# A change to a kernel

A Trainium2 kernel in Tile. Each change is traced through the code before it is run; then its result is given, and at the end why.

## The inputs

From the reference program:

~~~python
D_MODEL = 2048
BATCH = 1
SEQ = 256
DEPTH = 2
GRID_W = 64
N_BRANCH = 4
BRANCH_W = D_MODEL // N_BRANCH
SHORT_CONV = 3
HEAD_DIM = 64
N_Q_HEADS = BRANCH_W // HEAD_DIM
N_KV_HEADS = 2
KV_W = N_KV_HEADS * HEAD_DIM
Q_BLOCK = 128
ROPE_THETA = 10000.0
RWKV_N = 64
RWKV_H = BRANCH_W // RWKV_N
DECAY_LORA = 96
ICLR_LORA = 96
LONG_CONV = 31
RMS_EPS = 1e-6
GN_EPS = 64e-5
LN_EPS = 1e-5
SPLIT_SIZES = (
    BRANCH_W, BRANCH_W, BRANCH_W, BRANCH_W,
    BRANCH_W, KV_W, KV_W, BRANCH_W,
    BRANCH_W, BRANCH_W, BRANCH_W, BRANCH_W,
    BRANCH_W, BRANCH_W, BRANCH_W,
    N_BRANCH * D_MODEL,
)
P_IN = 13 * BRANCH_W + 2 * KV_W + N_BRANCH * D_MODEL
kernel_name = "bidir_parallel_hybrid_conv_gqa_rwkv7_conformer"
_first_inputs = setup_inputs
_narrow_inputs = setup_inputs
~~~

The reference program's inputs, by name, type and shape:

~~~text
x: float32 [1, 256, 2048]
norm_g: float32 [2, 2048]
w_in: float32 [2, 2048, 15104]
b_gate: float32 [2, 4, 2048]
conv_a_w: float32 [2, 3, 512]
q_norm_g: float32 [2, 64]
k_norm_g: float32 [2, 64]
w0: float32 [2, 2, 512]
w_lora_a: float32 [2, 2, 2048, 96]
w_lora_b: float32 [2, 2, 96, 512]
a0: float32 [2, 2, 512]
a_lora_a: float32 [2, 2, 2048, 96]
a_lora_b: float32 [2, 2, 96, 512]
mu_rkv: float32 [2, 2, 3, 512]
k_k: float32 [2, 512]
k_a: float32 [2, 512]
r_k: float32 [2, 8, 64]
gn_g: float32 [2, 512]
gn_b: float32 [2, 512]
dw_w: float32 [2, 31, 512]
dw_b: float32 [2, 512]
ln_g: float32 [2, 512]
ln_b: float32 [2, 512]
w_branch: float32 [2, 4, 512, 2048]
w_out: float32 [2, 2048, 2048]
final_norm_g: float32 [2048]
~~~

## The kernel

This version passes the check below. Parts that the changes do not touch are left out, as marked.

~~~python
import math
from contextlib import ExitStack, contextmanager
import numpy as np
import concourse.bass as bass
import concourse.tile as tile
from concourse import mybir
from concourse._compat import with_exitstack
F32 = mybir.dt.float32
F32R = mybir.dt.float32r
AF = mybir.ActivationFunctionType
ALU = mybir.AluOpType
AX = mybir.AxisListType
PSUM = bass.MemoryType.PSUM
DRAM = bass.MemoryType.DRAM
P = 128
D = 2048
S = 256
DEPTH = 2
W = 512
KT = D // P
NT = W // P
CH = 64
NCH = S // CH
LORA = 96
DECAY = math.exp(-0.5)
PAR = {}
# ... lines 27 to 32 left out
NPAR = _n
CST = {}
# ... lines 35 to 40 left out
NCST = _n
NKEEP = CST["bdones"]
C_A, C_B, C_C, C_D = 0, 2048, 2048 + 1280, 2048 + 1280 + 2048
C_G = 13 * W + 256
# ... lines 45 to 52 left out
    def hp(base, i):
        return [base + i * 64 + j for j in range(64)] + [base + (i + 4) * 64 + j for j in range(64)]
# ... lines 55 to 68 left out
TILES = tile_order()
SP, DVE, ACT = mybir.EngineType.SP, mybir.EngineType.DVE, mybir.EngineType.Activation
BR_ORDER = (0, 1, 3, 2)
def stream_order():
    t = lambda *names: [("B",) + x[:2] for n in names for x in TILES if x[0] in n]
    m = lambda br: [("M", br, g) for g in range(8)]
    return ([("L", j, 0) for j in range(3)] + t(("c_k", "c_r", "c_v"), ("k", "v"),
                                                ("q", "b_z", "a_cg", "a_x", "a_bg", "a_z"), ("d_gate", "d_val"))
            + [x for y in zip(m(0), m(1)) for x in y] + t(("d_z",)) + m(3) + t(("c_z",)) + m(2) + [("O", 0, g) for g in range(8)])
STREAM = stream_order()
NCHUNK = sum({"L": 2, "B": 2, "M": 5, "O": 4}[x[0]] for x in STREAM)
class Arena:
    U = 32
    def __init__(self, ap, words):
        self.ap, self.n = ap, words // self.U
        self.when = np.zeros(self.n)
        self.used = np.zeros(self.n, bool)
        self.live = {}
        self.peak = 0
    def get(self, words, keep=False, take=True, now=0.0):
        m = -(-words // self.U)
        best = None
# ... lines 91 to 115 left out
    def free(self):
        return int((~self.used).sum()) * self.U
    def put(self, j, m, when):
        self.used[j:j + m] = False
        self.when[j:j + m] = when
class Side:
    def __init__(self, gen, at, lead):
        self.gen, self.at, self.lead, self.alive = gen, at, lead, True
        self.due = self.want = self.net = 0
        self.purse = self
class Engine:
    def __init__(self, k, name):
        self.k, self.name, self.real = k, name, getattr(k.tc.nc, name)
# ... lines 129 to 163 left out
    def __init__(self, k):
        for n in ("tensor", "vector", "scalar", "gpsimd", "sync"):
            setattr(self, n, Engine(k, n))
class Kern:
    AHEAD = 3
    FAR = 1
    INFL = 1.05
    RAW = 9
    BUSY = 1.2
    SLACK = 0.4
    OVER = 1.5
    MM = -1.0
    RUN = 1056
    MC = -0.7
    PM = -1.5
    LN = -3.6
    LEAD = 1.7
    TWAIT = 24.0
    XSTEP = 1.0
    PARTS = 1
    LATE = 3.0
    LEAD_A = 2.0
    LEAD_B = 1.8
    LEAD_D = 1.0
    TAP = 1.0
    DMA = 2.5
    SLABS = 9
    ARENA = (32 + 474 + 32 + 8 - 8 + 16 - 64 + 128 + 16 + 6 - 88 - 16 - 8 - 16 - 32 * FAR - 32 * PARTS - 16) * 32
    def __init__(self, ctx, tc, io):
        self.tc, self.io = tc, io
        self.now = self.due = self.landed = 0.0
        self.clk = {"vector": 0.0, "scalar": 0.0}
        self.ring = [0.0] * 4
        self.rushing = False
        self.next = dict(self.clk)
        self.nc = Clocked(self)
        pool = lambda name, space=None: ctx.enter_context(
            tc.tile_pool(name=name, bufs=1, space=space) if space else tc.tile_pool(name=name, bufs=1))
        self.cst = pool("cst")
        self.wp = pool("wp")
# ... lines 204 to 208 left out
        self.cur = None
        self.arena = Arena(self.cst.tile([P, self.ARENA], F32, name="arena"), self.ARENA)
    def a(self, shape, keep=False):
        words = int(np.prod(shape[1:]))
        if self.cur is None:
            t = self.now
            while not self.arena.get(words, keep, False) and self.now < t + 50:
                self.now += 0.2
                self.pump()
        j, m = self.arena.get(words, keep, now=self.now)
        purse = self.cur.purse if self.cur else None
        if purse:
            purse.net += m * Arena.U
        ap = self.arena.ap[:, j * Arena.U:j * Arena.U + words]
        if len(shape) > 2:
            names = "abcd"[:len(shape) - 1]
            ap = ap.rearrange(f"p ({' '.join(names)}) -> p {' '.join(names)}",
                              **{k: v for k, v in zip(names, shape[1:])})
        self.arena.live[id(ap)] = (ap, m, purse, j)
        return ap
    def room(self, words):
        e = self.cur
        e.want, e.net = 0, 0
        while (self.arena.free() < words + 640 + sum(max(0, x.want - x.net) for x in self.side)
               or not self.arena.get(min(words, self.RUN), take=False)):
            yield 0.4
        e.want = words
    def f(self, *aps):
        for ap in aps:
            _, m, purse, j = self.arena.live.pop(id(ap))
            self.arena.put(j, m, max(self.now, self.due, self.landed + 3.0, *self.clk.values()) + self.OVER)
            if purse:
                purse.net -= m * Arena.U
    def slab(self, shape, dt=F32):
        self.n += 1
        return self.sp.tile(shape, dt, tag="slab", bufs=self.SLABS, name=f"slab_{self.n}")
    def scratch(self, shape):
        self.n += 1
        return self.dr.tile(shape, F32, name=f"scratch_{self.n}")
    def a1(self):
        return self.a([P, S])
    def psum(self, tag, bufs):
        self.n += 1
        return self.ps.tile([P, 512], F32, tag=tag, bufs=bufs, name=f"{tag}_{self.n}")
    def pside(self):
        self.ring = self.ring[1:] + [self.now + 1.5]
        return self.psum("sd", 4)
    def add(self, gen, lead=None):
        e = Side(gen, self.now, lead or self.LEAD)
        if self.cur:
            e.purse = self.cur.purse
        self.side.append(e)
        return e
    @contextmanager
    def rush(self):
        self.rushing = True
        with self.tc.high_priority():
            yield
        self.rushing = False
    def step(self, e):
        self.due = max(self.now, e.due)
        self.landed = 0.0
        self.cur = e
        c = next(e.gen, None)
        self.cur = None
        e.due = max(self.due, self.landed)
        if c is None:
            e.alive = False
            self.side.remove(e)
        else:
            e.at = self.now + c if c > 0 else e.due - c if c < 0 else e.due + self.SLACK
    def pump(self):
        for e in list(self.side):
            if e.at <= self.now and max(self.clk.values()) - self.now < e.lead and self.ring[-3] <= self.now:
                self.step(e)
    def drain(self, e):
        t = self.now
        e.lead = max(e.lead, self.LATE)
        while e.alive:
            if self.now > t + 300:
                raise RuntimeError(f"{e.gen.__name__} is stuck: {self.arena.free()} words free, "
                                   f"{[(x.gen.__name__, x.want, x.net, x.at) for x in self.side]}")
            self.now += 0.2
            self.pump()
    def consts(self):
        nc = self.nc
        self.c = self.cst.tile([P, NKEEP], F32, name="consts")
# ... lines 296 to 301 left out
        for l in range(DEPTH):
            t = self.cst.tile([P, NPAR], F32, name=f"par{l}")
            self.par.append(t)
        e = self.cst.tile([P, 4], F32, name="eps")
        for i, v in enumerate((1e-6, 64e-5, 1e-5)):
            nc.gpsimd.memset(e[:, i:i + 1], v)
        self.e_rms, self.e_gn, self.e_ln = (e[:, i:i + 1] for i in range(3))
        def zeros(name, shape):
            t = self.cst.tile(shape, F32, name=name)
            nc.gpsimd.memset(t, 0.0)
            return t
# ... lines 313 to 317 left out
        self.rd = self.cst.tile([P, NT, NCH, CH], F32, name="rd")
    def pc(self, name, i=0):
        o = PAR[name] + i
        return self.par[self.l][:, o:o + 1]
    def stream(self):
        for l in range(DEPTH):
            for j in range(NCHUNK):
                yield self.io["w"][l, j]
    def wtile(self, tag, bufs, dt=F32):
        self.n += 1
        return self.wp.tile([P, 1024], dt, tag=tag, bufs=bufs, name=f"{tag}_{self.n}")
    def load(self):
        src = next(self.src, None)
        if src is None:
            return False
        raw = self.wtile("raw", 3 + self.FAR)
        with self.tc.high_priority():
            self.nc.sync.dma_start(raw, src)
        self.raws.append(raw)
        return True
# ... lines 338 to 343 left out
        raw = self.raws.pop(0)
        hi = self.wtile("hi", 3, F32R)
# ... lines 346 to 351 left out
    def low(self, w):
        if w[1] is None:
            w[1] = self.wtile("lo", 2, F32R)
            with self.tc.high_priority():
                self.nc.vector.tensor_tensor(w[1], w[2], w[0].bitcast(F32), ALU.subtract)
    def chunk(self):
        while len(self.ready) < self.AHEAD and self.fetch():
            pass
        w = self.ready.pop(0)
        self.low(w)
        if self.ready:
            self.low(self.ready[0])
        return w[:2]
    def passes(self, o, w, xs, first, last):
        nc = self.nc
        hi, lo = w
        for i, (c, x) in enumerate(xs):
            nc.tensor.matmul(o, hi[:, c * P:(c + 1) * P], x[:, 0, :], start=first and i == 0, stop=False)
            nc.tensor.matmul(o, hi[:, c * P:(c + 1) * P], x[:, 1, :], start=False, stop=False)
            self.pump()
        for i, (c, x) in enumerate(xs):
            nc.tensor.matmul(o, lo[:, c * P:(c + 1) * P], x[:, 0, :], start=False, stop=last and i == len(xs) - 1)
            self.pump()
    def wide(self, o, w, xs, first, last):
        nc = self.nc
        hi, lo = w
        for i, (c, x) in enumerate(xs):
            nc.tensor.matmul(o, hi[:, c * P:(c + 1) * P], x, start=first and i == 0, stop=False)
            self.pump()
        for i, (c, x) in enumerate(xs):
            nc.tensor.matmul(o[:, 0], lo[:, c * P:(c + 1) * P], x[:, 0, :], start=False, stop=last and i == len(xs) - 1)
            self.pump()
    def tile_b(self, src):
        self.tiles += 1
        o = self.psum(*(("mb", 1) if self.tiles == 4 else ("mg", 3))).rearrange("p (a t) -> p a t", a=2)
        for j in range(2):
            w = self.chunk()
            self.wide(o, w, [(k % 8, src[k // 4][:, k % 4]) for k in range(j * 8, j * 8 + 8)], j == 0, j == 1)
        return o
    def tile_branch(self, y):
        ps = self.psum("mb", 1)
        w = self.chunk()
        for j in range(2):
            self.passes(ps[:, j * S:(j + 1) * S], w, [(j * NT + k, y[:, k]) for k in range(NT)], True, True)
        return ps.rearrange("p (j t) -> p j t", j=2)
    def whole(self, out, ps):
        nc = self.nc
        with self.tc.high_priority():
            nc.scalar.activation(out, ps[:, 1], AF.Copy)
            nc.vector.tensor_tensor(out, ps[:, 0], out, ALU.add)
        return out
    def operand(self):
        return self.slab([P, 4, 2, S], F32R)
    def split(self, hi, lo, src, scale=1.0):
        nc = self.nc
        nc.scalar.activation(hi, src, AF.Copy, scale=scale)
        nc.vector.scalar_tensor_tensor(lo, src, scale, hi.bitcast(F32), ALU.mult, ALU.subtract)
    def new_rstd(self, sums):
        self.rbc = self.a([P, S], True)
        self.rsqrt(sums, 1.0 / D, self.e_rms, self.rbc)
    def first_x(self):
        nc = self.nc
        self.l = 0
        self.rstd = None
        self.xT = [self.operand() for _ in range(4)]
        self.xs = [self.a([P, 4, S], True) for _ in range(4)]
        with self.tc.high_priority(), self.tc.manual_schedule(engines={SP, ACT, DVE}):
            nc.scalar.dma_start(self.par[0], self.io["par"][0])
            nc.scalar.preload_act_table_set("natural_log")
            raw, hi, lo = self.wtile("raw", 3 + self.FAR), self.wtile("hi", 3, F32R), self.wtile("lo", 2, F32R)
# ... lines 422 to 459 left out
            self.f(sq)
    def late_rstd(self, sq):
        yield 5.0
        sums = self.pside()[:, :S]
        self.nc.tensor.matmul(sums, self.ones, sq[:, 0], start=True, stop=True)
        self.new_rstd(sums)
        self.f(sq)
# ... lines 467 to 475 left out
                    nc.vector.scalar_tensor_tensor(t[:, i], x[:, j + i], self.pc("norm_g", self.hk + i), self.rbc,
                                                   ALU.mult, ALU.mult)
# ... lines 478 to 484 left out
    def evac(self, out, ps):
        self.whole(out, ps)
        if self.raw and self.rstd:
            self.drain(self.rstd)
        if self.raw:
            self.nc.vector.tensor_tensor(out, out, self.rbc, ALU.mult)
    def silu2(self, z):
        nc = self.nc
        s, y = self.a([P, S], True), self.a1()
        self.whole(y, z)
        nc.scalar.activation(s, y, AF.Tanh, scale=0.5)
        nc.vector.scalar_tensor_tensor(s, s, 1.0, y, ALU.add, ALU.mult)
        self.f(y)
        return s
    def finish(self, ys, i, y):
        self.split(ys[:, i, 0, :], ys[:, i, 1, :], y)
    def rsqrt(self, ps, scale, eps, out, made=None):
        nc = self.nc
        def after(i, prev, kind):
            self.tc.add_manual_dep(i.ins, prev.ins.name, mybir.DependencyInfo(kind, mybir.DependencyReason.DATA),
                                   reason="tables")
            return i
        sync, order = mybir.DependencyClass.Sync, mybir.DependencyClass.NoSync
        with self.tc.high_priority():
            if made:
                i = after(nc.scalar.preload_act_table_set("natural_log"), made, sync)
            ln = nc.scalar.activation(out, ps, AF.Ln, scale=scale, bias=eps)
            if made:
                after(ln, i, order)
            i = after(nc.scalar.preload_act_table_set("exp_and_others"), ln, order)
            after(nc.scalar.activation(out, out, AF.Exp, scale=-0.5), i, order)
    def branch_a(self, ys, i, u, bg, z):
        nc = self.nc
        yield from self.room(256)
# ... lines 519 to 524 left out
        yield 0.9
        nc.vector.tensor_tensor(y, y, bg, ALU.mult)
        nc.vector.tensor_tensor(y, y, z, ALU.mult)
        self.finish(ys, i, y)
        self.f(bg, z, y)
        yield 1.1
    def parts(self, x):
        self.n += 1
        n = int(np.prod(x.shape[1:]))
        t = self.wp.tile([P, 2, 512], F32R, tag="part", bufs=self.PARTS, name=f"part_{self.n}")
        hi, lo = t[:, 0, :n], t[:, 1, :n]
        view = lambda a: a.rearrange("p (a t) -> p a t", a=x.shape[1]) if len(x.shape) > 2 else a
        self.nc.scalar.activation(view(hi), x, AF.Copy)
        self.nc.vector.tensor_tensor(view(lo), x, view(hi).bitcast(F32), ALU.subtract)
        return hi, lo
    def exact(self, ps, stationary, parts):
        hi, lo = parts
        self.nc.tensor.matmul(ps, stationary, hi, start=True, stop=False)
        return self.nc.tensor.matmul(ps, stationary, lo, start=False, stop=True)
    def head_rstd(self, x):
        nc = self.nc
        out = self.a1()
        nc.scalar.activation(out, x, AF.Square)
        parts = self.parts(out)
        yield self.PM
        ps = self.pside()[:, :S]
        self.rsqrt(ps, 1.0 / 64, self.e_rms, out, self.exact(ps, self.bdr, parts))
        yield 0
        return out
    def norm_rope(self, x, rs, g, dst):
        nc = self.nc
        xn = self.a1()
        nc.vector.scalar_tensor_tensor(xn, x, g, rs, ALU.mult, ALU.mult)
        t = self.a1()
        nc.vector.tensor_tensor(t, xn, self.cos, ALU.mult)
        parts = self.parts(xn)
        yield self.PM
        ps = self.pside()
        self.exact(ps[:, :S], self.permr, parts)
        nc.vector.tensor_tensor(xn, ps[:, :S], self.sin, ALU.mult)
        for sl, d in dst:
            nc.vector.tensor_tensor(d, t[sl], xn[sl], ALU.add)
        self.f(t, xn)
        yield self.MM
    def branch_b(self, k, v, qz):
        nc = self.nc
        lo, hi = slice(0, 64), slice(64, 128)
        rs = yield from self.head_rstd(k)
        kz = self.kz
# ... lines 574 to 581 left out
        for i in range(NT):
            while len(qz) <= i:
                yield 0.5
            q, bz = qz[i]
            if i == 0:
                ys = self.ys[1] = self.operand()
            yield from self.room(2900)
            rs = yield from self.head_rstd(q)
            qr = self.a1()
            yield from self.norm_rope(q, rs, self.pc("qg"), [(slice(0, P), qr)])
            self.f(q, rs)
            pt = self.a([P, 2, 2, S])
            pes = []
# ... lines 595 to 634 left out
        self.f(vt)
    def conv_d(self, acc, i, u):
        nc = self.nc
        w = lambda j: self.pc("dw_w", j * NT + i)
        a = acc[:, i]
        nc.vector.tensor_scalar(a, u[:, 0:S], w(0), self.dwb2[:, i:i + 1], ALU.mult, ALU.add)
        for j in range(1, 31):
            nc.vector.scalar_tensor_tensor(a, u[:, j:j + S], w(j), a, ALU.mult, ALU.add)
            yield self.TAP
        self.f(u)
    def branch_d(self, acc, convs, dz):
        nc = self.nc
        for i in range(NT):
            while len(convs) <= i:
                yield 0.5
            yield from convs[i]
        while self.merged < 1:
            yield 0.5
        ys = self.ys[3] = self.operand()
        yield 0
        sq = self.a([P, NT, S])
        nc.vector.tensor_tensor(sq[:, 0:2], acc[:, 0:2], acc[:, 2:4], ALU.add)
        nc.vector.tensor_tensor(sq[:, 0], sq[:, 0], sq[:, 1], ALU.add)
        yield self.LN
        ps = self.pside()
        nc.tensor.matmul(ps[:, :S], self.ones, sq[:, 0], start=True, stop=True)
        for i in range(NT):
            nc.vector.scalar_tensor_tensor(acc[:, i], ps[:, :S], -1.0 / W, acc[:, i], ALU.mult, ALU.add)
            nc.scalar.activation(sq[:, i], acc[:, i], AF.Square)
        nc.vector.tensor_tensor(sq[:, 0:2], sq[:, 0:2], sq[:, 2:4], ALU.add)
        nc.vector.tensor_tensor(sq[:, 0], sq[:, 0], sq[:, 1], ALU.add)
        yield self.MM
        ps = self.pside()
        made = nc.tensor.matmul(ps[:, :S], self.ones, sq[:, 0], start=True, stop=True)
        self.f(sq)
        rs = self.a1()
        self.rsqrt(ps[:, :S], 0.25 / W, self.e_ln, rs, made)
        yield 0
        for i in range(NT):
            while len(dz) <= i:
                yield 0.5
            x = self.a1()
            nc.vector.scalar_tensor_tensor(x, acc[:, i], 0.5, rs, ALU.mult, ALU.mult)
            nc.scalar.activation(x, x, AF.Identity, scale=self.pc("ln_g", i), bias=self.pc("ln_b", i))
            t = self.a1()
            nc.scalar.activation(t, x, AF.Tanh, scale=0.5)
            yield 0
            nc.vector.scalar_tensor_tensor(x, t, 1.0, x, ALU.add, ALU.mult)
# ... lines 683 to 688 left out
    def rwkv(self, rkv, tl, cz):
        nc = self.nc
        lo, hi = slice(0, 64), slice(64, 128)
# ... lines 692 to 694 left out
        for d in range(2):
            kb = self.slab([P, NT, NCH, 2, CH])
            rd = self.rd
            dend = self.a([P, NT, NCH], True)
            gs = self.slab([P, NT, NCH, P])
            av2 = self.slab([P, 2, NT, S])
            al, vv = av2[:, 0], av2[:, 1]
            scr = self.scratch([P, NT * NCH, CH])
            flip = lambda x: x[:, ::-1] if d else x
            for p0 in range(0, NT, 2):
                pp = slice(p0, p0 + 2)
                v5 = lambda x: x.rearrange("p a (c t) -> p a c t", c=NCH)
                while self.cv < p0 + 1:
                    yield 0.5
                yield from self.room(3300)
                lbs = []
                for i in range(2):
                    lb = self.a([P, 2, P])
                    nc.gpsimd.dma_start(lb[:LORA], self.io["lorab"][l, d, :, :, (p0 + i) * P:(p0 + i + 1) * P])
                    lbs.append(lb)
                yield 0.3
                r2, k2 = self.a([P, 2, S]), self.a([P, 2, S])
                v2 = vv[:, pp]
                for i in range(2):
                    df = self.a([P, 3, S])
                    for j in range(3):
                        u = rkv[j][:, p0 + i]
                        prv = u[:, S + 1:1:-1] if d else u[:, 0:S]
                        nc.scalar.activation(df[:, j], prv, AF.Copy, scale=self.pc("mu", (d * 3 + j) * NT + p0 + i))
                    yield 0
# ... lines 725 to 733 left out
                for i in range(2):
                    nc.scalar.activation(rs[:, i], k2[:, i], AF.Square, scale=self.pc("k_k", p0 + i))
                yield 0
                for i in range(2):
                    p, lb = p0 + i, lbs[i]
                    ps = self.pside()
                    for j in range(2):
                        nc.tensor.matmul(ps[:, j * S:(j + 1) * S], lb[:LORA, j], tl[j][d][:LORA], start=True, stop=True)
                    self.f(lb)
                    nc.scalar.activation(flip(sg[:, i]), ps[:, :S], AF.Tanh, scale=0.5, bias=self.w0h[:, d * NT + p:d * NT + p + 1])
                    nc.scalar.activation(flip(ai[:, i]), ps[:, S:], AF.Tanh, scale=0.5, bias=self.a0h[:, d * NT + p:d * NT + p + 1])
                    yield 0.8
                parts = self.parts(rs)
                yield self.PM
                ps = self.pside()
                self.exact(ps, self.bdr, parts)
                made = nc.vector.tensor_scalar(rs, ps.rearrange("p (a t) -> p a t", a=2), 1e-24, None, ALU.max)
                self.rsqrt(rs, 1.0, 0.0, rs, made)
                yield 0.8
                nc.vector.tensor_scalar(sg, sg, 0.5, 0.5, ALU.mult, ALU.add)
                for i in range(2):
                    nc.vector.tensor_tensor_scan(sg[:, i], self.scan, sg[:, i], 0.0, ALU.mult, ALU.add)
                pi = self.a([P, 2, NCH, CH + 1])
                nc.vector.memset(pi[:, :, :, 0:1], 1.0)
                nc.scalar.activation(pi[:, :, :, 1:], v5(sg), AF.Exp, scale=-DECAY)
                pv = sg
                nc.scalar.activation(pv, sg, AF.Exp, scale=DECAY)
                yield 1.0
                for i in range(2):
                    nc.vector.scalar_tensor_tensor(rs[:, i], k2[:, i], self.pc("k_k", p0 + i), rs[:, i], ALU.mult, ALU.mult)
                yield 0.6
                nc.vector.scalar_tensor_tensor(v5(al[:, pp]), v5(rs), -1.0, pi[:, :, :, :CH], ALU.mult, ALU.mult)
                nc.vector.scalar_tensor_tensor(rs, ai, 1.0, rs, ALU.add, ALU.mult)
                yield 1.0
# ... lines 768 to 776 left out
                yield 1.0
                nc.vector.tensor_tensor(rd[:, pp], v5(r2), pi[:, :, :, 1:], ALU.mult)
                for i in range(2):
                    nc.vector.scalar_tensor_tensor(r2[:, i], r2[:, i], self.pc("r_k", p0 + i), ai[:, i], ALU.mult, ALU.mult)
                self.f(ai)
                yield 1.0
                nc.scalar.activation(dend[:, pp], pi[:, :, :, CH], AF.Copy)
                self.f(pi)
                yield 0
                parts = self.parts(r2)
                yield self.PM
                ps = self.pside()
                self.exact(ps, self.bdr, parts)
                ps2 = ps.rearrange("p (a t) -> p a t", a=2)
                if d == 0:
                    nc.vector.tensor_tensor(ysum[:, pp], ps2, v2, ALU.mult)
                else:
                    nc.vector.tensor_tensor(r2, ps2, v2, ALU.mult)
                    nc.vector.tensor_tensor(ysum[:, pp], ysum[:, pp], r2[:, :, ::-1], ALU.add)
                self.f(r2)
                for p in (p0, p0 + 1):
# ... lines 798 to 806 left out
                    nc.vector.tensor_tensor(gs[:, p, :, 0:CH], ps4[:, :, 0:CH],
                                            self.mlow[:, None, :].to_broadcast([P, NCH, CH]), ALU.mult)
                    nc.scalar.activation(gs[:, p, :, CH:], ps4[:, :, CH:], AF.Copy)
                    nc.gpsimd.dma_start(scr[:, p * NCH:(p + 1) * NCH], gs[:, p, :, CH:])
                    yield 0.8
            self.f(tl[0][d], tl[1][d])
            if d == 1:
                self.f(*rkv)
            self.cur.want = 0
            yield 4.0
            yield from self.room(2400)
            mb = self.a([P, 32, 32])
            for h in range(2):
                for b in range(2):
                    q0, r0 = (h * 2 + b) * 16, h * 64 + b * 32
                    nc.gpsimd.dma_start(mb[q0:q0 + 16], scr[r0:r0 + 32, :, b * 32:b * 32 + 32].rearrange("r n c -> n r c"))
            xi = self.a([P, 32, 32])
# ... lines 824 to 836 left out
            nc.vector.tensor_copy(xt[:64], xi[:64].rearrange("p r c -> p c r"))
            scr2 = self.scratch([2, 64, 32, 32])
            nc.gpsimd.dma_start(scr2[0], xi[:64])
            nc.gpsimd.dma_start(scr2[1], xt[:64])
            self.f(xi, xt)
            self.cur.want = 0
            yield from self.room(4300)
            bd = self.bd
            ready = []
            self.add(self.inverses(bd, gs, scr2, ready))
            out = []
            pre = self.add(self.chunks(0, out, bd, al, vv, kb, gs, rd))
            for p in range(NT):
# ... lines 850 to 856 left out
                for half in range(2):
# ... lines 858 to 865 left out
                    def mm2(lhs, rhs, c0=0):
                        ps = self.pside()
                        for c in range(c0, 2):
                            a, b = cols[c]
                            self.blocks(ps[:, a:b], lhs(c), rhs[:, a:b], True, True)
                        return ps
# ... lines 872 to 886 left out
                    for c in range(2):
# ... lines 888 to 902 left out
                        if b - a == P:
                            ps = self.pside()
                            nc.tensor.transpose(ps[:, :P], bs, self.ident)
                            s0 = self.a([P, P])
                            with self.rush():
                                nc.scalar.activation(s0, ps[:, :P], AF.Copy, scale=dend[:, p, 2 * half + c:2 * half + c + 1])
                            yield 0
                    self.f(hs, ls)
                if p % 2 == 0:
                    continue
                sq = self.a([P, 2, S])
                nc.scalar.activation(sq, y2, AF.Square)
                parts = self.parts(sq)
                yield self.PM
                ps = self.pside()
                made = self.exact(ps, self.bdr, parts)
                self.rsqrt(ps.rearrange("p (a t) -> p a t", a=2), 1.0 / 64, self.e_gn, sq, made)
                yield 0
                nc.vector.tensor_tensor(y2, y2, sq, ALU.mult)
                self.f(sq)
                yield 0.6
                for i in range(2):
                    nc.vector.scalar_tensor_tensor(ysum[:, p - 1 + i], flip(y2[:, i]), self.pc("gn_g", p - 1 + i),
                                                   ysum[:, p - 1 + i], ALU.mult, ALU.add)
                self.f(y2)
# ... lines 928 to 932 left out
        ys = self.operand()
# ... lines 934 to 941 left out
        self.ys[2] = ys
    def blocks(self, o, w, x, start, stop):
        self.nc.tensor.matmul(o, w, x, start=start, stop=stop)
    def inverses(self, bd, gs, scr, ready):
        nc = self.nc
        xt = bd["X"][0]
        for h in range(2):
            q0 = h * 32 + 16
            nc.gpsimd.dma_start(xt[h * 64 + 32:h * 64 + 64], scr[1, q0:q0 + 16].rearrange("n r c -> r n c"))
        for h in range(2):
            for b in range(2):
                q0, r0 = (h * 2 + b) * 16, h * 64 + b * 32
                nc.gpsimd.dma_start(bd["T"][0][r0:r0 + 32, :, r0:r0 + 32], scr[0, q0:q0 + 16].rearrange("n r c -> r n c"))
        yield self.TWAIT
        t = bd["T"][0]
        n = NT * NCH
        w1 = self.a([P, n, 32])
        ps = self.pside().rearrange("p (c n) -> p c n", c=n)
        for c in range(n):
            for h in range(2):
                hs = slice(h * 64, h * 64 + 64)
                nc.tensor.matmul(ps[h * 64:h * 64 + 32, c], gs[hs, c // NCH, c % NCH, CH:CH + 32], xt[hs, c], start=True, stop=True)
        for h in range(2):
            nc.scalar.activation(w1[h * 64:h * 64 + 32], ps[h * 64:h * 64 + 32], AF.Copy)
        yield self.MC
        ps = self.pside().rearrange("p (c n) -> p c n", c=n)
        for c in range(n):
            for h in range(2):
                ks = slice(h * 64, h * 64 + 32)
                nc.tensor.matmul(ps[h * 64:h * 64 + 32, c], w1[ks, c], t[ks, c, h * 64:h * 64 + 32], start=True, stop=True)
        self.f(w1)
        for h in range(2):
            nc.scalar.activation(t[h * 64 + 32:h * 64 + 64, :, h * 64:h * 64 + 32], ps[h * 64:h * 64 + 32], AF.Copy)
        yield self.MC
        ready.extend(range(NT))
        yield 0
    def chunks(self, n, out, bd, al, vv, kb, gs, rd):
        nc = self.nc
        lo, hi = slice(0, 64), slice(64, 128)
# ... lines 981 to 1005 left out
        nc.tensor.transpose(ps4[:, 3], al[:, p, ts], self.ident)
        for h, (dst, cols) in enumerate(((lo, slice(0, CH)), (hi, slice(CH, P)))):
            for j, src in enumerate((hi, lo)):
                nc.scalar.activation(ex[dst, j, :, CH:], ps4[src, 0:2, cols], AF.Copy)
            for c, src in enumerate((lo, hi)):
                nc.scalar.activation(ex[dst, 2:4, c, cols], ps4[src, 2:4, cols], AF.Copy)
            if h == 0:
                yield 0.6
        out.append((ex, mk, w))
        yield self.PM
    def layer(self, l):
        nc, io = self.nc, self.io
        self.l = l
        par = lambda n, w: self.par[l][:, PAR[n]:PAR[n] + w]
        self.n += 1
        dv = self.cst.tile([P, 24 + 8 + 8 + 4 + 4 + 4], F32, name=f"derived{l}")
        self.omu, self.w0h, self.a0h, self.kah, self.dwb2, self.gnb2 = (
            dv[:, a:b] for a, b in ((0, 24), (24, 32), (32, 40), (40, 44), (44, 48), (48, 52)))
        bg = self.cst.tile([P, 4 * KT], F32, name=f"b_gate{l}")
        nc.vector.tensor_scalar(bg, par("b_gate", 4 * KT), 0.5, None, ALU.mult)
        self.bgh, self.fng = bg, par("fng", KT)
        nc.vector.tensor_scalar(self.omu, par("mu", 24), -1.0, 1.0, ALU.mult, ALU.add)
        for o, n, w, f in ((self.w0h, "w0", 8, 0.5), (self.a0h, "a0", 8, 0.5), (self.kah, "k_a", 4, 0.5),
                           (self.dwb2, "dw_b", 4, 2.0), (self.gnb2, "gn_b", 4, 2.0)):
            nc.vector.tensor_scalar(o, par(n, w), f, None, ALU.mult)
        lt = [self.a([P, S], True) for _ in range(4)]
        tl = [[lt[0], lt[1]], [lt[3], lt[2]]]
        rkv = [self.a([P, NT, S + 2], True) for _ in range(3)]
        for u in rkv:
            nc.vector.memset(u[:, :, 0:1], 0.0)
            nc.vector.memset(u[:, :, S + 1:S + 2], 0.0)
        if l == 0:
            t = self.a([P, 2, P])
            nc.sync.dma_start(t, io["cst"][:, NKEEP:].rearrange("p (a n) -> p a n", a=2))
            rounded = self.cst.tile([P, 2, P], F32R, name="rounded")
            nc.scalar.activation(rounded, t, AF.Copy)
            self.f(t)
            self.bdr, self.permr = rounded[:, 0], rounded[:, 1]
        self.ys = [None] * 4
        self.merged = 0
        got = {}
        gens = [[] for _ in range(4)]
        acc = [None] * 8
        mT = []
        self.raw, self.hk = True, 0
        h = [self.operand() for _ in range(4)]
        norm = self.add(self.normalise(h))
        for n, (kind, a, i) in enumerate(STREAM):
            if n == self.RAW:
                self.drain(norm)
                self.f(self.rbc)
                self.raw, self.xT = False, h
            if kind == "L":
                ps = self.tile_b(self.xT)
                self.evac(lt[a], ps)
                nc.gpsimd.dma_start(lt[3][a * (P - LORA):(a + 1) * (P - LORA)], lt[a][LORA:])
                if a < 2:
                    nc.scalar.activation(lt[a][:LORA], lt[a][:LORA], AF.Tanh)
            elif kind == "B":
                self.tile_in(a, i, self.tile_b(self.xT), got, gens, rkv, tl)
            elif kind == "M":
                self.merge(l, a, i, acc, mT, gens[a])
                self.merged += i == 7
        self.project(l, mT)
# ... lines 1070 to 1118 left out
    def merge(self, l, br, g, acc, mT, gens):
        nc = self.nc
        first, last = br == BR_ORDER[0], br == BR_ORDER[-1]
        z = self.a([P, 2, S])
        for j in range(2):
            o = br * KT + 2 * g + j
            self.whole(z[:, j], self.tile_b(self.xT))
            nc.scalar.activation(z[:, j], z[:, j], AF.Tanh, scale=0.5, bias=self.bgh[:, o:o + 1])
        for e in gens:
            self.drain(e)
        psb = self.tile_branch(self.ys[br])
        if first:
            acc[g] = self.a([P, 2, S], True)
        with self.tc.high_priority():
            nc.vector.scalar_tensor_tensor(acc[g] if first else z, z, 1.0, psb, ALU.add, ALU.mult)
        if not first:
            nc.vector.tensor_tensor(acc[g], acc[g], z, ALU.add)
        self.f(z)
        if last:
            if g % 2 == 0:
                mT.append(self.operand())
            m, j = mT[-1], g % 2 * 2
            with self.tc.high_priority():
                self.split(m[:, j:j + 2, 0, :], m[:, j:j + 2, 1, :], acc[g], 0.25)
            self.f(acc[g])
    def project(self, l, mT):
        nc, io = self.nc, self.io
        last = l == DEPTH - 1
        src = io["xT"] if l == 0 else self.x1
        if not last:
            self.x1 = self.dr.tile([P, KT, S], F32, name=f"x{l}")
            self.l = l + 1
        xT, xs, sq = [], [], None
        for g in range(8):
            kk = slice(2 * g, 2 * g + 2)
# ... lines 1154 to 1167 left out
            elif not last:
                for j in range(2):
                    ps = self.tile_b(mT)
                    for i in range(2):
                        nc.vector.tensor_tensor(xr[:, j], ps[:, i], xr[:, j], ALU.add)
                nc.scalar.activation(s, xr, AF.Square)
                nc.vector.tensor_tensor(sq, sq, s, ALU.add)
                nc.vector.tensor_tensor(sq[:, 0], sq[:, 0], sq[:, 1], ALU.add)
                self.tc.keep_in_program_order(nc.scalar.preload_act_table_set("natural_log"))
                self.f(s)
                self.rstd = self.add(self.late_rstd(sq), 99.0)
            else:
                nc.vector.tensor_tensor(sq[:, 0], sq[:, 0], sq[:, 1], ALU.add)
                self.tc.keep_in_program_order(nc.scalar.preload_act_table_set("sqrt_and_others"))
                sums = self.pside()[:, :S]
                for j in range(2):
                    ps = self.tile_b(mT)
                    for i in (1, 0):
                        nc.vector.tensor_tensor(xr[:, j], ps[:, i], xr[:, j], ALU.add)
                    nc.scalar.activation(s[:, j], xr[:, j], AF.Square)
                    if j == 0:
                        nc.tensor.matmul(sums, self.ones, sq[:, 0], start=True, stop=False)
                for j in range(2):
                    nc.tensor.matmul(sums, self.ones, s[:, j], start=False, stop=j == 1)
                self.f(s)
            xs.append(xr)
            if last:
                for j in range(2):
                    nc.scalar.activation(xr[:, j], xr[:, j], AF.Copy, scale=self.fng[:, 2 * g + j:2 * g + j + 1])
                continue
            nc.sync.dma_start(self.x1[:, kk], xr)
            if g % 2 == 0:
                xT.append(self.operand())
            for j in range(2):
                k = 2 * g + j
                self.split(xT[-1][:, k % 4, 0, :], xT[-1][:, k % 4, 1, :], xr[:, j], self.pc("norm_g", k))
        self.xT, self.xs = xT, xs
        if not last:
            return
        self.rbc = self.a([P, S], True)
        nc.scalar.activation(self.rbc, sums, AF.Sqrt, scale=1.0 / D, bias=self.e_rms)
        nc.vector.reciprocal(self.rbc, self.rbc)
        self.f(sq)
        for g in range(8):
            n = 2 if g < 7 else 1
            for j in range(0, 2, n):
                k = slice(j, j + n)
                nc.vector.tensor_tensor(xs[g][:, k], xs[g][:, k], self.rbc[:, None, :].to_broadcast([P, n, S]), ALU.mult)
                (nc.sync if (g + j) % 2 else nc.scalar).dma_start(io["out"][:, 2 * g + j:2 * g + j + n], xs[g][:, k])
    def run(self):
        self.src = self.stream()
        self.ready, self.raws = [], []
        self.tiles = 0
        self.consts()
        self.first_x()
        with self.tc.manual_schedule(engines={mybir.EngineType.PE}):
            for l in range(DEPTH):
                self.layer(l)
@with_exitstack
def build(ctx: ExitStack, tc: tile.TileContext, io):
    Kern(ctx, tc, io).run()
def constants():
    c = np.zeros((P, NCST), np.float32)
    def put(name, a):
        c[:, CST[name]:CST[name] + a.shape[1]] = a
# ... lines 1233 to 1259 left out
def pack(inp):
# ... lines 1261 to 1263 left out
    def put(l, name, a):
        a = a.reshape(-1, P)
        par[l, :, PAR[name]:PAR[name] + a.shape[0]] = a.T
# ... lines 1267 to 1281 left out
    def tiles(mat):
        n = mat.shape[1] // P
        return mat.reshape(2, 8, P, n, P).transpose(3, 0, 2, 1, 4).reshape(2 * n, P, 1024)
    for l in range(DEPTH):
        n = 0
        wl, al = f["w_lora_a"][l], f["a_lora_a"][l]
        R = P - LORA
# ... lines 1289 to 1318 left out
def kernel(**inputs):
# ... lines 1320 to 1324 left out
    io = {k: nc.dram_tensor(k, v.shape, mybir.dt.from_np(v.dtype), kind="ExternalInput").ap() for k, v in arrays.items()}
    io["out"] = nc.dram_tensor("out_0_dram", (P, KT, S), F32, kind="ExternalOutput").ap()
# ... lines 1327 to 1332 left out
~~~

## The check

Each version is built for the chip and then run in the instruction-level simulator with its race detector on. The run must end, and the outputs must be finite and agree with the reference within bounds. A version can fail by a data race, a semaphore race, a deadlock, NaN or inf, wrong values, a read of memory that it has not written, or a refusal by the build. The simulator fills memory that was never written with NaN and refuses most reads of bytes that still belong to an earlier tile. Tile gives a tile its slot at its first write; tiles of one tag take their slots in the order in which the code first writes them, while other ready work may be reordered; a deadlock over slots is found when the kernel is built.

## Change 1, to the kernel above

~~~diff
--- before.py
+++ after.py
@@ -1,5 +1,5 @@
 import math
-from contextlib import ExitStack, contextmanager
+from contextlib import ExitStack, contextmanager, nullcontext
 import numpy as np
 import concourse.bass as bass
 import concourse.tile as tile
@@ -176,6 +176,7 @@
     RUN = 1056
     MC = -0.7
     PM = -1.5
+    HP = -2.5
     LN = -3.6
     LEAD = 1.7
     TWAIT = 24.0
@@ -184,7 +185,7 @@
     LATE = 3.0
     LEAD_A = 2.0
     LEAD_B = 1.8
-    LEAD_D = 1.0
+    LEAD_D = 1.4
     TAP = 1.0
     DMA = 2.5
     SLABS = 9
@@ -194,7 +195,7 @@
         self.now = self.due = self.landed = 0.0
         self.clk = {"vector": 0.0, "scalar": 0.0}
         self.ring = [0.0] * 4
-        self.rushing = False
+        self.rushing = self.held = False
         self.next = dict(self.clk)
         self.nc = Clocked(self)
         pool = lambda name, space=None: ctx.enter_context(
@@ -528,6 +529,10 @@
         self.finish(ys, i, y)
         self.f(bg, z, y)
         yield 1.1
+    def alone(self):
+        while self.held:
+            yield 0.2
+        self.held = True
     def parts(self, x):
         self.n += 1
         n = int(np.prod(x.shape[1:]))
@@ -539,14 +544,16 @@
         return hi, lo
     def exact(self, ps, stationary, parts):
         hi, lo = parts
+        self.held = False
         self.nc.tensor.matmul(ps, stationary, hi, start=True, stop=False)
         return self.nc.tensor.matmul(ps, stationary, lo, start=False, stop=True)
     def head_rstd(self, x):
         nc = self.nc
         out = self.a1()
         nc.scalar.activation(out, x, AF.Square)
+        yield from self.alone()
         parts = self.parts(out)
-        yield self.PM
+        yield 2 * self.HP
         ps = self.pside()[:, :S]
         self.rsqrt(ps, 1.0 / 64, self.e_rms, out, self.exact(ps, self.bdr, parts))
         yield 0
@@ -557,8 +564,9 @@
         nc.vector.scalar_tensor_tensor(xn, x, g, rs, ALU.mult, ALU.mult)
         t = self.a1()
         nc.vector.tensor_tensor(t, xn, self.cos, ALU.mult)
+        yield from self.alone()
         parts = self.parts(xn)
-        yield self.PM
+        yield self.HP
         ps = self.pside()
         self.exact(ps[:, :S], self.permr, parts)
         nc.vector.tensor_tensor(xn, ps[:, :S], self.sin, ALU.mult)
@@ -585,7 +593,7 @@
             q, bz = qz[i]
             if i == 0:
                 ys = self.ys[1] = self.operand()
-            yield from self.room(2900)
+            yield from self.room(2400)
             rs = yield from self.head_rstd(q)
             qr = self.a1()
             yield from self.norm_rope(q, rs, self.pc("qg"), [(slice(0, P), qr)])
@@ -648,27 +656,30 @@
             while len(convs) <= i:
                 yield 0.5
             yield from convs[i]
-        while self.merged < 1:
+        while not self.lull:
             yield 0.5
-        ys = self.ys[3] = self.operand()
-        yield 0
-        sq = self.a([P, NT, S])
+        yield from self.room(800)
+        sq = self.a([P, 2, S])
         nc.vector.tensor_tensor(sq[:, 0:2], acc[:, 0:2], acc[:, 2:4], ALU.add)
         nc.vector.tensor_tensor(sq[:, 0], sq[:, 0], sq[:, 1], ALU.add)
-        yield self.LN
+        yield 2 * self.LN
         ps = self.pside()
         nc.tensor.matmul(ps[:, :S], self.ones, sq[:, 0], start=True, stop=True)
         for i in range(NT):
             nc.vector.scalar_tensor_tensor(acc[:, i], ps[:, :S], -1.0 / W, acc[:, i], ALU.mult, ALU.add)
-            nc.scalar.activation(sq[:, i], acc[:, i], AF.Square)
-        nc.vector.tensor_tensor(sq[:, 0:2], sq[:, 0:2], sq[:, 2:4], ALU.add)
-        nc.vector.tensor_tensor(sq[:, 0], sq[:, 0], sq[:, 1], ALU.add)
-        yield self.MM
+            nc.scalar.activation(sq[:, int(i > 0)], acc[:, i], AF.Square)
+            if i:
+                nc.vector.tensor_tensor(sq[:, 0], sq[:, 0], sq[:, 1], ALU.add)
+        yield self.LN
         ps = self.pside()
         made = nc.tensor.matmul(ps[:, :S], self.ones, sq[:, 0], start=True, stop=True)
         self.f(sq)
         rs = self.a1()
         self.rsqrt(ps[:, :S], 0.25 / W, self.e_ln, rs, made)
+        while self.merged < 1:
+            yield 0.5
+        ys = self.ys[3] = self.operand()
+        self.cur.want = 0
         yield 0
         for i in range(NT):
             while len(dz) <= i:
@@ -706,10 +717,11 @@
                 v5 = lambda x: x.rearrange("p a (c t) -> p a c t", c=NCH)
                 while self.cv < p0 + 1:
                     yield 0.5
-                yield from self.room(3300)
+                yield from self.room(3136)
+                buf = self.a([P, 2 * NCH * (CH + 1)])
                 lbs = []
                 for i in range(2):
-                    lb = self.a([P, 2, P])
+                    lb = buf[:, i * 2 * P:(i + 1) * 2 * P].rearrange("p (j n) -> p j n", j=2)
                     nc.gpsimd.dma_start(lb[:LORA], self.io["lorab"][l, d, :, :, (p0 + i) * P:(p0 + i + 1) * P])
                     lbs.append(lb)
                 yield 0.3
@@ -739,10 +751,10 @@
                     ps = self.pside()
                     for j in range(2):
                         nc.tensor.matmul(ps[:, j * S:(j + 1) * S], lb[:LORA, j], tl[j][d][:LORA], start=True, stop=True)
-                    self.f(lb)
                     nc.scalar.activation(flip(sg[:, i]), ps[:, :S], AF.Tanh, scale=0.5, bias=self.w0h[:, d * NT + p:d * NT + p + 1])
                     nc.scalar.activation(flip(ai[:, i]), ps[:, S:], AF.Tanh, scale=0.5, bias=self.a0h[:, d * NT + p:d * NT + p + 1])
                     yield 0.8
+                yield from self.alone()
                 parts = self.parts(rs)
                 yield self.PM
                 ps = self.pside()
@@ -753,7 +765,7 @@
                 nc.vector.tensor_scalar(sg, sg, 0.5, 0.5, ALU.mult, ALU.add)
                 for i in range(2):
                     nc.vector.tensor_tensor_scan(sg[:, i], self.scan, sg[:, i], 0.0, ALU.mult, ALU.add)
-                pi = self.a([P, 2, NCH, CH + 1])
+                pi = buf.rearrange("p (a c t) -> p a c t", a=2, c=NCH)
                 nc.vector.memset(pi[:, :, :, 0:1], 1.0)
                 nc.scalar.activation(pi[:, :, :, 1:], v5(sg), AF.Exp, scale=-DECAY)
                 pv = sg
@@ -781,8 +793,9 @@
                 self.f(ai)
                 yield 1.0
                 nc.scalar.activation(dend[:, pp], pi[:, :, :, CH], AF.Copy)
-                self.f(pi)
+                self.f(buf)
                 yield 0
+                yield from self.alone()
                 parts = self.parts(r2)
                 yield self.PM
                 ps = self.pside()
@@ -813,8 +826,9 @@
             if d == 1:
                 self.f(*rkv)
             self.cur.want = 0
+            self.lull = d == 1
             yield 4.0
-            yield from self.room(2400)
+            yield from self.room(2304)
             mb = self.a([P, 32, 32])
             for h in range(2):
                 for b in range(2):
@@ -840,7 +854,7 @@
             nc.gpsimd.dma_start(scr2[1], xt[:64])
             self.f(xi, xt)
             self.cur.want = 0
-            yield from self.room(4300)
+            yield from self.room(1500)
             bd = self.bd
             ready = []
             self.add(self.inverses(bd, gs, scr2, ready))
@@ -912,6 +926,7 @@
                     continue
                 sq = self.a([P, 2, S])
                 nc.scalar.activation(sq, y2, AF.Square)
+                yield from self.alone()
                 parts = self.parts(sq)
                 yield self.PM
                 ps = self.pside()
@@ -1012,7 +1027,7 @@
             if h == 0:
                 yield 0.6
         out.append((ex, mk, w))
-        yield self.PM
+        yield self.HP
     def layer(self, l):
         nc, io = self.nc, self.io
         self.l = l
@@ -1043,6 +1058,7 @@
             self.bdr, self.permr = rounded[:, 0], rounded[:, 1]
         self.ys = [None] * 4
         self.merged = 0
+        self.lull = False
         got = {}
         gens = [[] for _ in range(4)]
         acc = [None] * 8
@@ -1129,17 +1145,21 @@
         psb = self.tile_branch(self.ys[br])
         if first:
             acc[g] = self.a([P, 2, S], True)
-        with self.tc.high_priority():
-            nc.vector.scalar_tensor_tensor(acc[g] if first else z, z, 1.0, psb, ALU.add, ALU.mult)
-        if not first:
-            nc.vector.tensor_tensor(acc[g], acc[g], z, ALU.add)
+        if last and g % 2 == 0:
+            mT.append(self.operand())
+        n = 1 if last and g == 7 else 2
+        for j in range(0, 2, n):
+            k, o = slice(j, j + n), g % 2 * 2 + j
+            with self.tc.high_priority():
+                nc.vector.scalar_tensor_tensor((acc[g] if first else z)[:, k], z[:, k], 1.0, psb[:, k], ALU.add, ALU.mult)
+            with self.tc.high_priority() if n == 1 else nullcontext():
+                if not first:
+                    nc.vector.tensor_tensor(acc[g][:, k], acc[g][:, k], z[:, k], ALU.add)
+            if last:
+                with self.tc.high_priority():
+                    self.split(mT[-1][:, o:o + n, 0, :], mT[-1][:, o:o + n, 1, :], acc[g][:, k], 0.25)
         self.f(z)
         if last:
-            if g % 2 == 0:
-                mT.append(self.operand())
-            m, j = mT[-1], g % 2 * 2
-            with self.tc.high_priority():
-                self.split(m[:, j:j + 2, 0, :], m[:, j:j + 2, 1, :], acc[g], 0.25)
             self.f(acc[g])
     def project(self, l, mT):
         nc, io = self.nc, self.io
@@ -1173,12 +1193,10 @@
                 nc.scalar.activation(s, xr, AF.Square)
                 nc.vector.tensor_tensor(sq, sq, s, ALU.add)
                 nc.vector.tensor_tensor(sq[:, 0], sq[:, 0], sq[:, 1], ALU.add)
-                self.tc.keep_in_program_order(nc.scalar.preload_act_table_set("natural_log"))
                 self.f(s)
-                self.rstd = self.add(self.late_rstd(sq), 99.0)
             else:
                 nc.vector.tensor_tensor(sq[:, 0], sq[:, 0], sq[:, 1], ALU.add)
-                self.tc.keep_in_program_order(nc.scalar.preload_act_table_set("sqrt_and_others"))
+                self.tc.keep_in_program_order(nc.scalar.preload_act_table_set("natural_log"))
                 sums = self.pside()[:, :S]
                 for j in range(2):
                     ps = self.tile_b(mT)
@@ -1200,13 +1218,14 @@
                 xT.append(self.operand())
             for j in range(2):
                 k = 2 * g + j
-                self.split(xT[-1][:, k % 4, 0, :], xT[-1][:, k % 4, 1, :], xr[:, j], self.pc("norm_g", k))
+                with self.tc.high_priority():
+                    self.split(xT[-1][:, k % 4, 0, :], xT[-1][:, k % 4, 1, :], xr[:, j], self.pc("norm_g", k))
         self.xT, self.xs = xT, xs
         if not last:
+            self.tc.keep_in_program_order(nc.scalar.preload_act_table_set("natural_log"))
+            self.rstd = self.add(self.late_rstd(sq), 99.0)
             return
-        self.rbc = self.a([P, S], True)
-        nc.scalar.activation(self.rbc, sums, AF.Sqrt, scale=1.0 / D, bias=self.e_rms)
-        nc.vector.reciprocal(self.rbc, self.rbc)
+        self.new_rstd(sums)
         self.f(sq)
         for g in range(8):
             n = 2 if g < 7 else 1
~~~

### Trace

**Step 1. The hunks in order.**
- Import `nullcontext`; `HP = -2.5`; `LEAD_D` 1.0 to 1.4; `self.held` set False. These are host-side values.
- `alone()`: a generator that spins while `held`, then sets it. `exact` clears it. The tag concerned is "part" with `bufs=self.PARTS`, which is 1.
- `head_rstd`, `norm_rope`: `alone` before `parts`, longer yields.
- `branch_b`: room 2900 to 2400.
- `branch_d`: waits on `self.lull`, takes room 800, `sq` shrinks from `[P, NT, S]` to `[P, 2, S]`, and the `merged` wait and `operand()` move after the rsqrt.
- `rwkv`: one `buf` of 2·4·65 = 520 words holds both `lb` tiles and later `pi`; room 3300 to 3136; `alone` three times; `self.lull = d == 1`; rooms 2304 and 1500.
- `chunks`: last yield `HP`.
- `layer`: `lull = False`.
- `merge`: operand allocated earlier, column loop for the last group.
- - `project`: one table preload and `late_rstd` move, the last layer's preload changes its set to natural_log; the final rstd goes through `new_rstd`.

**Step 2. `held` and the one "part" slot.** Question: can `held` stay True for ever? Every `alone()` is followed by `parts`, a yield and `exact`, in `head_rstd`, `norm_rope`, three places in `rwkv`. `exact` sets `self.held = False`. In `rwkv` the order is `yield from self.alone()`, `parts = self.parts(rs)`, `yield self.PM`, `self.exact(...)`. Each holder needs only time to proceed; `pside` does not block in the host model. A printed `parts` without `alone` is absent; left-out lines may hold one, and then the flag would simply not be taken. `exact` elsewhere would at worst release early, giving the older behaviour. When two generators do interleave without the flag, the second `parts` writes its tile first before the first tile's matmul is issued: PE is in program order, and that matmul precedes the second's. The slot wait is satisfiable. Closed by `self.held = False` in `exact`.

**Step 3. Does `alone` change arena state?** `head_rstd` allocates `out` before `alone`; a waiting generator keeps its words while the holder holds its own. The holder allocates nothing between `parts` and `exact`. No cycle from this.

**Step 4. `buf` as `lb`, then `pi`.** `lb = buf[:, i * 2 * P:(i + 1) * 2 * P]`: columns 0 to 255 and 256 to 511, within 520. The rearrange gives `[P, 2, P]`; `lb[:LORA, j]` is `[96, 128]`, as before. DMA on gpsimd writes 96 partitions; matmul reads the same. `pi = buf.rearrange("p (a c t) -> p a c t", a=2, c=NCH)`: 520/8 = 65, so `[P, 2, 4, 65]`. `memset` writes t = 0 and `activation` writes t = 1 to 64, so all is written before the reads. WAR: the matmuls on `lb` precede the `pi` writes in program order, and both access the same arena tile, so Tile's access history orders them. `self.f(lb)` is gone, and `self.f(buf)` uses the id under which `a` recorded it: `a` returns the two-dimensional `ap` with `len(shape) == 2` unmodified, and `buf` is that object. Does the arena's `pop(id(ap))` match? `self.arena.live[id(ap)]` stores the returned object, so yes.

Is `lbs` used past this? The loop is `p, lb = p0 + i, lbs[i]`; nothing printed frees them afterwards.

**Step 5. Room in rwkv.** `room(3136)` with `want` 3136. The old set had two 256-word `lb` and a `pi` of 520 rounded to 544. `buf` is 544. Old peak freed 512 before `pi`; the change takes 544 from the start. After room, `a` fails if no gap exists; `get`'s tail is left out. Run for p0: buf 544, r2 and k2 1024, df 768 (possibly freed), rs, sg, ai 512 each = 1536. Sum without df: 3104; with df in place while r2, k2 are live: 2336. 3104 is below 3136 by 32 words. kb is a slab. Fragmentation is the builder's matter, decided in host code by left-out lines.

**Step 6. The other rooms.** 2304: mb 1024, xi 1024 and left-out lines. xt is not shown to be allocated here in print; mb could be freed first. `room(1500)` replaces 4300 ahead of `inverses`, `chunks` and the state loop. `self.add` inherits the purse from `self.cur`, so their needs count there. In `inverses` `w1` takes 16·32 = 512 words. `a` with `cur` set does not wait, so a full arena would be an immediate error in `get`. Total ARENA: 32 + 474 + 32 + 8 − 8 + 16 − 64 + 128 + 16 + 6 − 88 − 16 − 8 − 16 − 32 − 32 − 16 = 432 units, 13824 words. rwkv frees `rkv` (3·4·258 = 3096 words, 3168 rounded) and `tl` earlier at d = 1. The total live set cannot be formed, since lines of `chunks` and of the state loop are left out. The suspicion remains open as a build-time risk.

**Step 7. `branch_d` waiting on `lull`.** `lull` becomes True only at `self.lull = d == 1` after the second direction's pair loop. Who drains branch D? BR_ORDER is 0, 1, 3, 2, and `merge` runs `for e in gens: self.drain(e)` for br 3 before br 2. Does rwkv advance during that drain? `drain` calls `self.pump()`, which steps every side, rwkv included, while `self.now` grows by 0.2, up to 300. rwkv needs rkv and `tl`, produced early in STREAM, and `cz`, whose tile `c_z` comes after m(3). Before `lull`, the printed code waits on `self.cv` only, from c_v early. The d = 0 loop past the pairs does not visibly need cz; its use is at the end, in left-out lines near `ys = self.operand()`. So D can get its signal before c_z. At d = 0, `lull = False`, which is harmless: it was False. The flag is reset per layer in `layer`, before any `add` of that layer's branches.

**Step 8. Room order between D and rwkv.** D waits in `room(800)` with `acc` held (4·256 words). rwkv after `lull` yields 4.0 and asks 2304. `room` requires free of words + 640 plus other sides' unmet `want - net`. `e.want, e.net = 0, 0` at the start, so a waiting generator reserves nothing and the two cannot block each other by reservation alone. D after room: `sq` 512, freed, then `rs` 256, so `net` is 256 at `self.cur.want = 0`. While it waits for `merged < 1`, `want` is 800, so up to 544 stay reserved; the main stream's `a` checks only `get`, but its merges drain branches A and B, whose `room` counts that reservation. Merge 0 does not drain rwkv. The reservation ends with `self.cur.want = 0` after the wait.

**Step 9. D's smaller `sq`.** First use: `sq[:, 0:2]` = acc pairs; sum into `sq[:, 0]`; matmul with ones reads it. Then for i = 0 Square writes `sq[:, 0]`: WAR against the matmul, and the acc update already reads that matmul's PSUM. For i = 1 Square writes `sq[:, 1]`, add into 0; i = 2 and i = 3 repeat. All four are summed. `made` reads `sq[:, 0]`. The mean's `-1/W` scaling is unchanged. PSUM: the second `pside` follows the readers of the first.

**Step 10. Slabs.** `ys[3] = self.operand()` still after `merged >= 1`, now after rs; same slab order class as before, since D previously allocated it at the same condition. "slab" has 9 slots. Order matters: D's operand takes its turn at its first write, in the dz loop. If rwkv's d = 1 slabs are written first, both are still needed at once; previously D could write ys[3] earlier. Live then: h 4, kb, gs, av2 3, leaving 2 for ys[1] and ys[3]; ys[0] is released by its merge before ys[3] is made. That is 9. In rwkv's end, `ys[2]` comes after its gs, kb release, or after ys[1]. In merge the mT operand is made before its splits, and for g even only; previously just after the `z` add. Nothing else claims a slab between. Closed by the unchanged order `mT.append(self.operand())` once per even g.

**Step 11. Merge slices.** `k, o = slice(j, j + n), g % 2 * 2 + j`: for g = 7, j = 0 gives o = 2, j = 1 gives 3, k widths 1. For other last g: n = 2, o = 0 or 2. `o` shadows the earlier loop's o, already used. When `first`, n = 2, and the output is acc[g]. `split` on `[P, 1, S]` pieces matches. The VectorE instruction has one PSUM input, `psb`, which the Trainium skill permits: at most one tensor input from PSUM.

**Step 12. Project and final rstd.** `late_rstd` is added after the last split rather than inside g = 7; `sq` stays live and is freed there. `self.rstd` is set before the next `layer` calls `evac`. On the last layer `new_rstd(sums)` uses Ln with bias e_rms, then Exp at −0.5: (sums/D + eps)^−0.5, equal to the old reciprocal of Sqrt. The Trainium skill on ScalarE says a function missing from the active set gives garbage; here natural_log is preloaded, and `rsqrt` preloads "exp_and_others" after `ln`. Between the moved natural_log preload and Ln, ScalarE runs Square and Copy, which the same page places as filler in every set for the cheap functions copy, square-like. In layer 0 the preload comes after the splits, and between it and `late_rstd`'s Ln the next layer's ScalarE work could be Copy only until the drain, since `evac` precedes Tanh: `self.evac(lt[a], ps)` drains `rstd`, then Tanh is issued. In `rsqrt` the Exp preload is tied by `after`.

But `normalise` and side generators of the old layer: by then `normalise` is drained at `n == self.RAW` and the branch generators through merges. Closed by the drain in `evac`.

**Step 13. Weighing.** No data or value fault follows from the printed lines. Riskiest new access is `pi` over the `lb` bytes; Tile's tracking of the arena tile together with program order closes it. The residual risks are arena exhaustion after `room(1500)` and slab order, both found at build. The forecast is a pass.

Verdict before the run: it passes the check (chance of passing: 73 in 100).

### Result

The version passed the check. It also gave the right result on a Trainium2 chip.

## Why change 1 passed

A near version deadlocked:

~~~text
DeadlockException: Deadlock detected!
Tile part_182_1357 (needed by I-1358, InstActivation from kernel.py::161) is waiting for a slot of tag 'part' of pool 'wp' (bufs=1); all of that tag's slots are held by part_181_1349.
Tile hi_192_1425 (needed by I-1426, InstActivation from kernel.py::161) is waiting for a slot of tag 'hi' of pool 'wp' (bufs=3); all of that tag's slots are held by hi_175_1323, hi_184_1367, hi_188_1395.
Tile lo_193_1427 (needed by I-1428, InstTensorTensor from kernel.py::161) is waiting for a slot of tag 'lo' of pool 'wp' (bufs=2); all of that tag's slots are held by lo_185_1369, lo_189_1397.
[cut]
~~~

From that version to this one:

~~~diff
--- before.py
+++ after.py
@@ -196,5 +196,5 @@
         self.clk = {"vector": 0.0, "scalar": 0.0}
         self.ring = [0.0] * 4
-        self.rushing = False
+        self.rushing = self.held = False
         self.next = dict(self.clk)
         self.nc = Clocked(self)
@@ -530,4 +530,8 @@
         self.f(bg, z, y)
         yield 1.1
+    def alone(self):
+        while self.held:
+            yield 0.2
+        self.held = True
     def parts(self, x):
         self.n += 1
@@ -541,4 +545,5 @@
     def exact(self, ps, stationary, parts):
         hi, lo = parts
+        self.held = False
         self.nc.tensor.matmul(ps, stationary, hi, start=True, stop=False)
         return self.nc.tensor.matmul(ps, stationary, lo, start=False, stop=True)
@@ -547,4 +552,5 @@
         out = self.a1()
         nc.scalar.activation(out, x, AF.Square)
+        yield from self.alone()
         parts = self.parts(out)
         yield 2 * self.HP
@@ -559,4 +565,5 @@
         t = self.a1()
         nc.vector.tensor_tensor(t, xn, self.cos, ALU.mult)
+        yield from self.alone()
         parts = self.parts(xn)
         yield self.HP
@@ -748,4 +755,5 @@
                     nc.scalar.activation(flip(ai[:, i]), ps[:, S:], AF.Tanh, scale=0.5, bias=self.a0h[:, d * NT + p:d * NT + p + 1])
                     yield 0.8
+                yield from self.alone()
                 parts = self.parts(rs)
                 yield self.PM
@@ -788,4 +796,5 @@
                 self.f(buf)
                 yield 0
+                yield from self.alone()
                 parts = self.parts(r2)
                 yield self.PM
@@ -918,4 +927,5 @@
                 sq = self.a([P, 2, S])
                 nc.scalar.activation(sq, y2, AF.Square)
+                yield from self.alone()
                 parts = self.parts(sq)
                 yield self.PM
~~~

Tag "part" has one slot (`bufs=self.PARTS`, `PARTS = 1`), and PE keeps code order under `manual_schedule`. A generator writes its part, yields, and only later issues the matmuls in `exact` that let the slot go. The change makes those delays unequal: `2 * self.HP` is -5.0, `self.HP` -2.5, `self.PM` -1.5, and `step` turns them into `e.due - c`. A later generator can therefore reach `exact` first. Its matmul then stands ahead of the older one on PE, yet needs a part whose slot the older part holds until its own matmul has run. That is a cycle.

`while self.held:` in `alone`, cleared in `exact`, keeps one part open at a time, so write order and PE order agree.

The near version lacks exactly this: part_182_1357 waits for the slot of part_181_1349. The waits for 'hi' and 'lo' are likely consequences of the stopped PE. The message does not name the two generators; `head_rstd` with its 5.0 delay being overtaken is likely. The kernel before the change yielded `self.PM` at all the printed sites, which likely kept the order. The deciding rule comes from the code and the stated slot rule; the message confirms the wait for the slot, though the printed part does not show the order on PE.

The trace in hindsight. The forecast was right. Step 2 chose the right place and closed that `held` is always cleared, but it missed what the flag is for.

False, step 2: "that matmul precedes the second's. The slot wait is satisfiable." Delays of 5.0, 2.5 and 1.5 can put the second part's matmul first; the near version then deadlocked. Also false there: an early release would not give "the older behaviour", since the older delays were equal at the printed sites; with the new delays it would bring back the near version's hazard.

False, step 12: "places as filler in every set for the cheap functions copy, square-like". The ScalarE page names relu, copy, identity and abs, not square.

False, step 7: "waits on `self.cv` only". The printed `rwkv` also waits in `room` and, with this change, in `alone`.

Step 13 ranked `pi` over `lb` as riskiest and omitted the part slot. Steps 5, 6, 7 and 10 rested partly on left-out lines; the pass settles their arena, lull and slab doubts for this build. The arena sum of 432 units, 13824 words, recounts correctly.

To carry over. When a change gives different delays to generators that share a one-slot tag and feed an engine kept in program order, check that the consumers are issued in the order of the first writes, or that a flag held from first write to consumer forces it.
